# A change to a kernel

A Trainium2 kernel in Tile. Each change is traced through the code before it is run; then its result is given, and at the end why.

## The inputs

From the reference program:

~~~python
D_MODEL = 1024
BATCH = 1
SEQ = 256
DEPTH = 2
HEAD_DIM = 64
A_HEADS = 8
A_KV = 2
B_HEADS = 8
B_KV = 2
C_HEADS = 16
D_FF = 2816
GRID_W = 64
Q_BLOCK = 128
WINDOW = 128
NA_KH = 8
NA_KW = 16
ROPE_THETA = 10000.0
EPS = 1e-6
EVEN_IN = (A_HEADS + 2 * A_KV + B_HEADS + 2 * B_KV) * HEAD_DIM
EVEN_OUT = (A_HEADS + B_HEADS) * HEAD_DIM
ODD_IN = 3 * C_HEADS * HEAD_DIM
ODD_OUT = C_HEADS * HEAD_DIM
NEG_INF = -1e30
kernel_name = "hybrid_axial_window_neighbourhood_encoder"
_drawn_inputs = setup_inputs
def setup_inputs(seed: int = 0) -> dict:
    key = jax.random.key(seed)
    ks = iter(jax.random.split(key, 32))
    f32 = jnp.float32
    n_even = (DEPTH + 1) // 2
    n_odd = DEPTH // 2
    def w(shape, fan_in):
        return jax.random.normal(next(ks), shape, f32) * (fan_in ** -0.5)
    def gain(shape):
        return 1.0 + 0.1 * jax.random.normal(next(ks), shape, f32)
    return {
        "x": jax.random.normal(next(ks), (BATCH, SEQ, D_MODEL), f32),
        "ffn1_norm": gain((DEPTH, D_MODEL)),
        "ffn1_w_gate": w((DEPTH, D_MODEL, D_FF), D_MODEL),
        "ffn1_w_up": w((DEPTH, D_MODEL, D_FF), D_MODEL),
        "ffn1_w_down": w((DEPTH, D_FF, D_MODEL), D_FF),
        "mix_norm": gain((DEPTH, D_MODEL)),
        "ffn2_norm": gain((DEPTH, D_MODEL)),
        "ffn2_w_gate": w((DEPTH, D_MODEL, D_FF), D_MODEL),
        "ffn2_w_up": w((DEPTH, D_MODEL, D_FF), D_MODEL),
        "ffn2_w_down": w((DEPTH, D_FF, D_MODEL), D_FF),
        "even_w_in": w((n_even, D_MODEL, EVEN_IN), D_MODEL),
        "a_q_norm": gain((n_even, HEAD_DIM)),
        "a_k_norm": gain((n_even, HEAD_DIM)),
        "b_sink": 0.5 * jax.random.normal(next(ks), (n_even, B_HEADS), f32),
        "even_w_out": w((n_even, EVEN_OUT, D_MODEL), EVEN_OUT),
        "odd_w_qkv": w((n_odd, D_MODEL, ODD_IN), D_MODEL),
        "c_rel_bias": 0.1 * jax.random.normal(next(ks), (n_odd, C_HEADS, 2 * NA_KH - 1, 2 * NA_KW - 1), f32),
        "odd_w_out": w((n_odd, ODD_OUT, D_MODEL), ODD_OUT),
        "final_norm": gain((D_MODEL,)),
    }
def setup_inputs(seed=0):
    import zlib
    import numpy as np
    out = dict(_drawn_inputs(seed))
    spreads = {}
    factors = {'a_q_norm': 7.02, 'a_k_norm': 7.752, 'b_sink': 42.889, 'c_rel_bias': 3.317}
    for name, (base, spread) in spreads.items():
        noise = np.random.default_rng([zlib.crc32(name.encode()), seed]).standard_normal(out[name].shape)
        drawn = base * np.exp(spread * noise) if base else spread * noise
        out[name] = __import__('jax').numpy.asarray(drawn.astype(out[name].dtype))
    for name, factor in factors.items():
        out[name] = (out[name] * factor).astype(out[name].dtype)
    return out
~~~

## The kernel

This version passes the check below. Parts that the changes do not touch are left out, as marked.

~~~python
from contextlib import ExitStack
import numpy as np
import concourse.bass as bass
import concourse.tile as tile
from concourse import mybir
F32 = mybir.dt.float32
F32R = mybir.dt.float32r
BF16 = mybir.dt.bfloat16
AF = mybir.ActivationFunctionType
ALU = mybir.AluOpType
AX = mybir.AxisListType
PSUM = bass.MemoryType.PSUM
P = 128
T = 256
NT = 2
D = 1024
KD = D // P
FF = 2816
HD = 64
GRID_W = 64
ROWS = T // GRID_W
EPS = 1e-6
THETA = 10000.0
# ... lines 24 to 35 stand in the diff
        inv = f(THETA) ** (-np.arange(0, dim, 2, dtype=f) / f(dim))
        a = pos.astype(f)[:, None] * inv[None, :]
        return np.cos(a), np.sin(a)
    pos = np.arange(T)
    c1, s1 = angles(pos, HD)
# ... lines 41 to 46 left out
    tab = np.stack([ax_c, ax_s, ro_c, ro_s, ro_c * f(SCALE), ro_s * f(SCALE)], 1)
    tab = tab.reshape(NT, P, 6, HD).transpose(1, 0, 2, 3).reshape(P, NT * 6 * HD)
    ident = np.eye(P, dtype=f)
# ... lines 50 to 58 left out
    mats = np.concatenate([ident, far0, far1, near], 1)
# ... lines 60 to 63 left out
class Trunk:
    def __init__(self, ctx, tc, a, out):
        self.ctx, self.tc, self.nc, self.a, self.out = ctx, tc, tc.nc, a, out
        pool = lambda name, bufs, **kw: ctx.enter_context(tc.tile_pool(name=name, bufs=bufs, **kw))
        self.one = pool("one", 1)
# ... lines 69 to 78 stand in the diff
    def bank(self, tag):
        return self.acc.tile([P, 512], F32, tag=tag, name=self.name(tag))
    def t(self, shape, tag, bufs=1, dtype=F32):
        return self.ph.tile(shape, dtype, tag=tag, name=self.name(tag), bufs=bufs)
    def phase(self, body, *args):
        with self.tc.tile_pool(name=self.name("phase"), bufs=1, reuse_waits="tile") as self.ph:
            body(*args)
    def spawn(self, gen, wait=0):
        task = [wait, gen]
        self.tasks.append(task)
        return task
    def step(self, task):
        try:
            task[0] = next(task[1])
# ... lines 93 to 141 stand in the diff
        self.nc.vector.tensor_tensor(lo, src, hi.bitcast(F32), op=ALU.subtract)
    def rstd(self, ss, n, width):
        nc = self.nc
        v = self.two.tile([P, 16], F32, tag="var", name=self.name("var"))
        nc.vector.tensor_scalar(v[:, :n], ss, 1.0 / width, EPS, op0=ALU.mult, op1=ALU.add)
# ... lines 147 to 161 stand in the diff
        hi = self.one.tile([P, 4, P], F32R, tag=f"hT{tt}{half}h", name=self.name("th"))
        lo = self.one.tile([P, 4, P], F32R, tag=f"hT{tt}{half}l", name=self.name("tl"))
        for j in range(4):
            b = half * 4 + j
            nc.tensor.transpose(tb[:, j * P : (j + 1) * P], self.x[tt][:, b * P : (b + 1) * P], self.ident)
        for j in range(4):
            b = half * 4 + j
            g = self.gains[:, i * KD + b : i * KD + b + 1]
            sl = slice(j * P, (j + 1) * P)
            nc.scalar.activation(hi[:, j, :], tb[:, sl], AF.Copy, scale=g)
            nc.vector.scalar_tensor_tensor(
                lo[:, j, :], tb[:, sl], g, hi[:, j, :].bitcast(F32), op0=ALU.mult, op1=ALU.subtract
            )
# ... lines 175 to 186 stand in the diff
        for i in range(n):
            self.nc.tensor.transpose(tb[:, i * P : (i + 1) * P], src[:, i * P : (i + 1) * P], self.ident)
        dest += self.split_psum(tb, n, tag)
        yield from ()
    def split_psum(self, tb, n, tag):
        hi = self.t([P, n, P], f"{tag}h", 1, F32R)
        lo = self.t([P, n, P], f"{tag}l", 1, F32R)
# ... lines 194 to 224 stand in the diff
                nc.vector.scalar_tensor_tensor(
# ... lines 226 to 237 stand in the diff
        Y = [[self.bank(("o", "s", "pj")[tt + i // 2]) for i in range(len(parts[tt]))] for tt in range(NT)]
        def use(f, tt, i):
            while len(gT[tt]) <= f:
# ... lines 241 to 256 stand in the diff
                    ps = use(f, tt, i)
                self.add_to_x(tt, sl, ps, 0.5)
# ... lines 259 to 298 stand in the diff
        S = self.bank("s").rearrange("p (h k) -> p h k", h=2)
        for i in range(2):
            (qh, ql), (kh, kl) = qT[b0 + i], kT(b0 + i)
            nc.tensor.matmul(S[:, i, :], qh[sl], kh[sl], start=True, stop=False)
            nc.tensor.matmul(S[:, i, :], qh[sl], kl[sl], start=False, stop=False)
            nc.tensor.matmul(S[:, i, :], ql[sl], kh[sl], start=False, stop=not masked)
            if masked:
# ... lines 306 to 322 stand in the diff
            src = S
            nc.vector.tensor_reduce(m, S, axis=AX.X, op=ALU.max, negate=True)
        else:
            grid = lambda t: t.rearrange("p (m k) -> p m k", k=GRID_W)
            src = self.t([P, 2, T], "p", 4)
# ... lines 328 to 331 left out
            mm = m
            m = self.t([P, 2], "m2", 6)
            nc.vector.tensor_scalar(m, mm, -1.0, None, op0=ALU.mult)
        by = [1.0, 1.0]
        if scale is not None:
            by = scale(tt, b0, s)
            mm = m
# ... lines 339 to 360 stand in the diff
        r = self.t([P, 2], "r", 6)
# ... lines 362 to 368 stand in the diff
        t1 = self.t([P, heads, HD], f"t1_{heads}", 2)
        t2 = self.t([P, heads, HD], f"t2_{heads}", 2)
        def times(o, i, t):
            if r is None:
                nc.vector.tensor_tensor(o, i, t, op=ALU.mult)
            else:
                nc.vector.scalar_tensor_tensor(o, i, r, t, op0=ALU.mult, op1=ALU.mult)
        times(t1, x, b(C))
        for ax in range(axial):
            w = HD // axial
            for half in range(2):
                o = slice(ax * w + half * w // 2, ax * w + (half + 1) * w // 2)
                i = slice(ax * w + (1 - half) * w // 2, ax * w + (2 - half) * w // 2)
                times(t2[:, :, o], x[:, :, i], b(S)[:, :, o])
        if heads == 8:
            view = lambda t: t.rearrange("p (s j) d -> p s j d", s=2)
            for s in range(2):
# ... lines 386 to 400 stand in the diff
            "a": [[self.gtab[:, tt, i, :] for i in range(4)] for tt in range(NT)],
            "b": [[self.tab[:, tt, i, :] for i in (4, 5, 2, 3)] for tt in range(NT)],
        }
# ... lines 404 to 454 stand in the diff
                    self.finish(task)
                return qT[g][tt]
            return self.attend(
                q,
                lambda b: kT[g],
                lambda b, s, kc: vv[g][kc][:, s * HD : s * HD + HD],
                f"oT{g}",
                oT[g],
                EVEN_GAP[g],
# ... lines 464 to 493 stand in the diff
        for h in range(4):
            for j in range(2):
                off = (h0 + h) * 465 + (5 - j) * 31 - 48
                src = bass.AP(rel.tensor, rel.offset + off, [[1, 64], [31, 6], [1, 64]])
                nc.sync.dma_start(bias[64 * j : 64 * j + 64, h, :, :], src)
# ... lines 499 to 536 stand in the diff
                    if rs[tt] is None:
                        rs[tt] = self.t([P, 1], f"rs{tt}")
                        nc.vector.tensor_scalar(rs[tt], r, SCALE, None, op0=ALU.mult)
# ... lines 540 to 563 stand in the diff
        sq = self.one.tile([P, 512], F32, tag="sq", name=self.name("sq"))
        nc.scalar.activation(sq[:, : sl.stop - sl.start], x, AF.Square, accum_out=ss)
        nc.vector.tensor_tensor(x, x, self.last_gain[:, sl], op=ALU.mult)
        v = self.two.tile([P, 1], F32, tag="vpart", name=self.name("v"), bufs=4)
        more = EPS if sl.start == 0 else self.v
        nc.vector.tensor_scalar(v, ss, 1.0 / D, more, op0=ALU.mult, op1=ALU.add)
        self.v = v
        if sl.stop == D:
# ... lines 572 to 574 left out
            lo, hi = slice(0, 512), slice(512, 1024)
            nc.scalar.activation(self.x[tt][:, lo], self.x[tt][:, lo], AF.Copy, scale=r)
            nc.vector.tensor_scalar(self.x[tt][:, hi], self.x[tt][:, hi], r, None, op0=ALU.mult)
# ... lines 578 to 610 stand in the diff
        nc.sync.dma_start(self.tab, a["c_tab"].rearrange("p (t i d) -> p t i d", t=NT, i=6))
        m16 = one.tile([P, 3 * P], BF16, tag="m16", name="m16")
        nc.gpsimd.tensor_copy(m16, mats[:, 0 : 3 * P])
        self.ident16 = m16[:, 0:P]
        self.far = [m16[:, P : 2 * P], m16[:, 2 * P : 3 * P]]
        sink = one.tile([P, 8], F32, tag="sink", name="sink")
# ... lines 617 to 624 left out
        for tt in range(NT):
            for i in range(2):
                nc.gpsimd.tensor_tensor(self.gtab[:, tt, 2 * i, :], self.tab[:, tt, 0, :], gq[:, i, :], op=ALU.mult)
                for o in range(0, HD, 16):
                    n = o + 16 if o % 32 == 0 else o - 16
                    nc.gpsimd.tensor_tensor(
                        self.gtab[:, tt, 2 * i + 1, o : o + 16],
                        self.tab[:, tt, 1, o : o + 16],
# ... lines 633 to 647 stand in the diff
    "odd_w_qkv", "c_rel_bias", "odd_w_out", "final_norm",
]
def kernel(**inputs):
    import concourse.bacc as bacc
    from concourse.bass_utils import run_bass_kernel_spmd
# ... lines 653 to 655 left out
    given["c_rel_bias"] = np.ascontiguousarray(given["c_rel_bias"][..., ::-1])
    gains = [inputs[n][l] for l in range(2) for n in ("ffn1_norm", "mix_norm", "ffn2_norm")]
    given["gains"] = np.ascontiguousarray(np.stack(gains).reshape(6 * KD, P).T)
    for n, v in {**given, **constants()}.items():
        arrays[f"in_{n}"] = v
# ... lines 661 to 667 stand in the diff
~~~

## The check

Each version is built for the chip and then run in the instruction-level simulator with its race detector on. The run must end, and the outputs must be finite and agree with the reference within bounds. A version can fail by a data race, a semaphore race, a deadlock, NaN or inf, wrong values, a read of memory that it has not written, or a refusal by the build. The simulator fills memory that was never written with NaN and refuses most reads of bytes that still belong to an earlier tile. Tile gives a tile its slot at its first write; tiles of one tag take their slots in the order in which the code first writes them, while other ready work may be reordered; a deadlock over slots is found when the kernel is built. The race detector takes semaphore waits and drains, with what follows from them, as order. Queue order serves between TensorE's matmuls and transposes, except in the row-tile case below; on another engine it does not order a compute instruction's write after an earlier compute instruction's read, whatever the distance. It also counts as data races, when nothing orders them, two engines on one PSUM bank and 32-partition quadrant, reads included; two matmuls from different row tiles of one tiling mode into one bank and quadrant; and two Pool instructions in which different Q7 cores both read or both write the same 16 partitions, the cores being counted from each operand's start partition. A wait on an engine's compute instruction covers its earlier compute instructions. Most reads of SBUF or PSUM bytes last written under another tensor's name are refused, padding included.

## Change 1, to the kernel above

~~~diff
--- before.py
+++ after.py
@@ -24,12 +24,20 @@
 NEG = -1e30
 SCALE = HD ** -0.5
 FF_CHUNKS = [512, 512, 512, 512, 384, 384]
-UNIT = 2048
-SUB = 1024
+PIECES = 16
+AHEAD = 15
 HELD = 4
-X_WAIT, GLU_WAIT, KEY_WAIT, Q_WAIT, NAT_WAIT = 3, 3, {"a": 6, "b": 4}, 6, 4
+X_WAIT, R_WAIT, GLU_WAIT, NAT_WAIT, ROPE_WAIT = 2, 3, 2, 3, 4
+KA_WAITS = (2, 2)
+QA_WAIT = 3
 EVEN_GAP = {"a": 2, "b": 2}
-ODD_GAP = [4, 4]
+ODD_GAP = [3, 3]
+WARM = 8
+START = (8, 4, 5, 12)
+ORDERED = {mybir.EngineType.PE, mybir.EngineType.Activation, mybir.EngineType.DVE}
+class Piece:
+    def __init__(self, raw, uses, first):
+        self.raw, self.uses, self.first, self.parts = raw, uses, first, None
 def constants():
     f = np.float32
     def angles(pos, dim):
@@ -69,10 +77,11 @@
         self.two = pool("two", 2)
         self.ph = None
         self.raw = pool("raw", 3)
-        self.wp = pool("wp", 8)
+        self.wp = pool("wp", PIECES)
         self.acc = pool("acc", 2, space=PSUM)
         self.n = 0
         self.tasks = []
+        self.units, self.whole, self.queue, self.live = self.plan(), [], [], 0
     def name(self, s):
         self.n += 1
         return f"{s}_{self.n}"
@@ -93,49 +102,106 @@
         except StopIteration:
             self.tasks.remove(task)
             task[1] = None
+    def finish(self, task):
+        while task[1] is not None:
+            self.step(task)
     def tick(self):
         for task in list(self.tasks):
             task[0] -= 1
             if task[0] <= 0 and task[1] is not None:
                 self.step(task)
-    def finish(self, task):
-        while task[1] is not None:
-            self.step(task)
-    def weights(self, pieces, nk, w):
-        nc = self.nc
+        if self.live < AHEAD:
+            self.supply()
+    def plan(self):
+        a = self.a
+        def columns(w2d, spans, units=None):
+            w = sum(n for _, n in spans)
+            k = 0
+            for nk in units or [4, 4]:
+                pieces, o = [], 0
+                for c0, n in spans:
+                    src = w2d[k * P : (k + nk) * P, c0 : c0 + n].rearrange("(k p) n -> p k n", p=P)
+                    pieces.append(((slice(0, P), slice(0, nk), slice(o, o + n)), src))
+                    o += n
+                yield pieces, nk, w, [2]
+                k += nk
+        def ffn(n, l, stage):
+            c0 = 0
+            for w in FF_CHUNKS:
+                first = [1, 1, 2, 4] if stage == 0 and c0 == 0 else None
+                yield from columns(a[n + "_w_gate"][l], [(c0, w)], first)
+                yield from columns(a[n + "_w_up"][l], [(c0, w)])
+                c0 += w
+            for f in range(0, FF // P, 2):
+                src = a[n + "_w_down"][l][f * P : (f + 2) * P, :].rearrange("(k p) n -> p k n", p=P)
+                yield [(slice(0, P), src)], 2, D, [2, 3 if stage == 5 else 2]
+        def even():
+            w_in, w_out = a["even_w_in"][0], a["even_w_out"][0]
+            for spans in ([(512, 256), (1280, 256)], [(768, 512)], [(0, 512)]):
+                yield from columns(w_in, spans)
+            for g in (1, 0):
+                for nh in range(2):
+                    pieces = []
+                    for s in range(2):
+                        r0 = g * 512 + s * 256
+                        src = w_out[r0 : r0 + 256, nh * 512 : nh * 512 + 512].rearrange("(j p) n -> p j n", p=HD)
+                        pieces.append((slice(64 * s, 64 * s + 64), src))
+                    yield pieces, 4, 512, [2]
+        def odd():
+            w_qkv, w_out = a["odd_w_qkv"][0], a["odd_w_out"][0]
+            for g in range(2):
+                for i in (1, 0, 2):
+                    yield from columns(w_qkv, [(i * D + g * 512, 512)])
+            for g in range(2):
+                for nh in range(2):
+                    src = w_out[g * 512 : g * 512 + 512, nh * 512 : nh * 512 + 512].rearrange("(j p) n -> p j n", p=P)
+                    yield [(slice(0, P), src)], 4, 512, [2]
+        yield from ffn("ffn1", 0, 0)
+        yield from even()
+        yield from ffn("ffn2", 0, 2)
+        yield from ffn("ffn1", 1, 3)
+        yield from odd()
+        yield from ffn("ffn2", 1, 5)
+    def load(self):
+        unit = next(self.units, None)
+        if unit is None:
+            return
+        pieces, nk, w, uses = unit
         raw = self.raw.tile([P, nk, w], F32, tag="raw", name=self.name("raw"))
         for sl, src in pieces:
-            nc.sync.dma_start(raw[sl], src)
-        step = max(1, SUB // w)
-        parts = []
-        for k in range(0, nk, step):
-            m = min(step, nk - k)
-            hi = self.wp.tile([P, m, w], F32R, tag="hi", name=self.name("hi"))
-            lo = self.wp.tile([P, m, w], F32R, tag="lo", name=self.name("lo"))
-            nc.scalar.activation(hi, raw[:, k : k + m, :], AF.Copy)
-            nc.vector.tensor_tensor(lo, raw[:, k : k + m, :], hi.bitcast(F32), op=ALU.subtract)
-            parts += [(hi[:, i, :], lo[:, i, :]) for i in range(m)]
-        return parts
-    def columns(self, w2d, spans, unit=UNIT):
-        w = sum(n for _, n in spans)
-        nk = min(KD, unit // w)
-        if KD % nk:
-            nk = KD // 2
-        parts = []
-        for k in range(0, KD, nk):
-            pieces, o = [], 0
-            for c0, n in spans:
-                src = w2d[k * P : (k + nk) * P, c0 : c0 + n].rearrange("(k p) n -> p k n", p=P)
-                pieces.append(((slice(0, P), slice(0, nk), slice(o, o + n)), src))
-                o += n
-            parts += self.weights(pieces, nk, w)
-        return parts
-    def mm(self, ps, lh, w, first, last):
-        (h, l), (wh, wl) = lh, w
+            self.nc.sync.dma_start(raw[sl], src)
+        new = [
+            Piece(raw[:, k, c : min(c + 512, w)], uses[c // 512], k + c == 0) for k in range(nk) for c in range(0, w, 512)
+        ]
+        self.whole += new
+        self.queue += new
+    def supply(self):
+        if not self.whole:
+            return
+        piece = self.whole.pop(0)
+        if piece.first:
+            self.load()
+        w = piece.raw.shape[-1]
+        hi = self.wp.tile([P, w], F32R, tag="hi", name=self.name("hi"))
+        lo = self.wp.tile([P, w], F32R, tag="lo", name=self.name("lo"))
+        self.split(hi, lo, piece.raw)
+        piece.parts = (hi, lo)
+        self.live += 1
+    def take(self, n):
+        while len(self.queue) < n:
+            self.load()
+        got, self.queue = self.queue[:n], self.queue[n:]
+        return got
+    def mm(self, ps, lh, piece, first, last, sl=slice(None)):
+        while piece.parts is None:
+            self.supply()
+        (h, l), (wh, wl) = lh, (t[:, sl] for t in piece.parts)
         mm = self.nc.tensor.matmul
         mm(ps, h, wh, start=first, stop=False)
         mm(ps, h, wl, start=False, stop=False)
         mm(ps, l, wh, start=False, stop=last)
+        piece.uses -= 1
+        self.live -= piece.uses == 0
         self.tick()
     def split(self, hi, lo, src):
         self.nc.scalar.activation(hi, src, AF.Copy)
@@ -147,15 +213,16 @@
         r = self.two.tile([P, 16], F32, tag=f"rstd{n}", name=self.name("rstd"), bufs=4)
         nc.gpsimd.tensor_tensor(r[:, :n], v[:, :n], self.mhalf[:, :n], op=ALU.pow)
         return r
-    def row_rstd(self, tt):
+    def row_rstd(self, tt, dest):
         nc = self.nc
         ss = self.two.tile([P, 2], F32, tag="ss", name=self.name("ss"))
         for i in range(2):
             sq = self.one.tile([P, 512], F32, tag="sq", name=self.name("sq"))
             nc.scalar.activation(sq, self.x[tt][:, i * 512 : i * 512 + 512], AF.Square, accum_out=ss[:, i : i + 1])
+            yield 1
         s = self.two.tile([P, 1], F32, tag="s1", name=self.name("s1"))
         nc.vector.tensor_tensor(s, ss[:, 0:1], ss[:, 1:2], op=ALU.add)
-        return self.rstd(s, 1, D)[:, 0:1]
+        dest[tt] = self.rstd(s, 1, D)[:, 0:1]
     def prepare(self, tt, i, half, dest):
         nc = self.nc
         tb = self.bank("tp")
@@ -175,12 +242,11 @@
         dest += [(hi[:, j, :], lo[:, j, :]) for j in range(4)]
         yield from ()
     def ready(self, tt):
-        for task in self.prep[tt]:
+        for task in self.prep[tt][:2]:
             self.finish(task)
         return self.hT[tt]
     def rstd_of(self, tt):
-        if self.r[tt] is None:
-            self.r[tt] = self.row_rstd(tt)
+        self.finish(self.prep[tt][2])
         return self.r[tt]
     def split_T(self, src, n, tag, dest):
         tb = self.bank("tp")
@@ -194,31 +260,29 @@
         flat = lambda t: t.rearrange("p a b -> p (a b)")
         self.split(flat(hi), flat(lo), tb[:, : n * P])
         return [(hi[:, i, :], lo[:, i, :]) for i in range(n)]
-    def project(self, hT, w, tag):
+    def project(self, hT, pieces, tag):
         ps = self.bank(tag)
-        n = len(w)
+        n = len(pieces)
         for k in range(n):
-            self.mm(ps[:, : w[k][0].shape[-1]], hT[k], w[k], k == 0, k == n - 1)
+            self.mm(ps[:, : pieces[k].raw.shape[-1]], hT[k], pieces[k], k == 0, k == n - 1)
         return ps
     def add_to_x(self, tt, sl, ps, scale):
         self.nc.vector.scalar_tensor_tensor(
             self.x[tt][:, sl], ps, scale, self.x[tt][:, sl], op0=ALU.mult, op1=ALU.add
         )
-    def ffn(self, wg, wu, wd, first):
+    def ffn(self):
         nc = self.nc
         gT = [[], []]
         tasks = [[], []]
-        c0 = 0
         for ci, w in enumerate(FF_CHUNKS):
-            unit = 512 if first and ci == 0 else UNIT
-            G = self.columns(wg, [(c0, w)], unit)
+            G = self.take(KD)
             silu = []
             for tt in range(NT):
                 g = self.project(self.ready(tt), G, "s")
                 s = self.t([P, 512], "silu", 2)
                 nc.scalar.activation(s[:, :w], g[:, :w], AF.Silu, scale=self.rstd_of(tt))
                 silu.append(s)
-            U = self.columns(wu, [(c0, w)])
+            U = self.take(KD)
             for tt in range(NT):
                 u = self.project(self.hT[tt], U, "pj")
                 m = self.t([P, 512], "glu", 2)
@@ -226,12 +290,8 @@
                     m[:, :w], u[:, :w], self.r[tt], silu[tt][:, :w], op0=ALU.mult, op1=ALU.mult
                 )
                 tasks[tt].append(self.spawn(self.split_T(m, w // P, f"g{tt}_{ci}_", gT[tt]), GLU_WAIT))
-            c0 += w
         nf = FF // P
         W = {}
-        def rows(f0):
-            src = wd[f0 * P : (f0 + 2) * P, :].rearrange("(k p) n -> p k n", p=P)
-            W[f0], W[f0 + 1] = self.weights([(slice(0, P), src)], 2, D)
         parts = [[slice(0, 512), slice(512, 1024)] for _ in range(NT)]
         if self.stage == 6:
             parts[1] = [slice(0, 512), slice(512, 768), slice(768, 1024)]
@@ -241,16 +301,16 @@
                 self.finish(tasks[tt].pop(0))
             sl = parts[tt][i]
             ps = Y[tt][i][:, : sl.stop - sl.start]
-            self.mm(ps, gT[tt][f], (W[f][0][:, sl], W[f][1][:, sl]), f == 0, f == nf - 1)
+            at = slice(sl.start % 512, (sl.stop - 1) % 512 + 1)
+            self.mm(ps, gT[tt][f], W[f][sl.start // 512], f == 0, f == nf - 1, at)
             return ps
-        for f in range(0, nf - HELD, 2):
-            rows(f)
-            for j in range(2):
-                for tt in range(NT):
-                    for i in range(len(parts[tt])):
-                        use(f + j, tt, i)
-        for f in range(nf - HELD, nf, 2):
-            rows(f)
+        for f in range(nf - HELD):
+            W[f] = self.take(2)
+            for tt in range(NT):
+                for i in range(len(parts[tt])):
+                    use(f, tt, i)
+        for f in range(nf - HELD, nf):
+            W[f] = self.take(2)
         for tt in range(NT):
             for i, sl in enumerate(parts[tt]):
                 for f in range(nf - HELD, nf):
@@ -259,40 +319,36 @@
                 self.after(tt, sl)
     def attend(self, qT, kT, v, tag, dest, gap, sink=None, bias=None, scale=None):
         steps = [(tt, b0, s) for tt in range(NT) for b0 in (0, 2) for s in range(2)]
-        S, pT, O = {}, {}, {}
-        def scores(n):
-            if n < len(steps):
-                tt, b0, s = steps[n]
-                S[n] = self.scores(tt, b0, s, qT(tt), kT, sink is not None)
-                S[n] = self.softmax(S[n], tt, b0, s, sink, bias, scale)
-        def weigh(n):
-            tt, b0, _ = steps[n]
-            if b0 == 0:
-                O[tt] = self.bank("o")
-            for i in range(2):
-                for kc in range(2):
-                    for s in range(2):
-                        self.nc.tensor.matmul(
-                            O[tt][64 * s : 64 * s + 64, (b0 + i) * P : (b0 + i + 1) * P],
-                            v(b0 + i, s, kc),
-                            pT[n + s][:, i, kc, :],
-                            start=(kc == 0),
-                            stop=(kc == 1),
-                        )
-            if b0 == 2:
-                dest[tt] = self.split_psum(O[tt], 4, f"{tag}{tt}")
-        scores(0)
-        yield gap
-        scores(1)
-        yield gap
-        for n in range(len(steps)):
-            pT[n] = self.transposed(S[n])
-            scores(n + 2)
+        n = len(steps)
+        p, sums, pT, O = {}, {}, {}, {}
+        for i in range(n + 4):
+            if 0 <= i - 1 < n:
+                self.normalise(p[i - 1], *sums[i - 1])
+            if 0 <= i - 2 < n:
+                pT[i - 2] = self.transposed(p[i - 2])
+            if i < n:
+                tt, b0, s = steps[i]
+                S = self.scores(tt, b0, s, qT(tt), kT, sink is not None)
+                p[i], *sums[i] = self.exps(S, tt, b0, s, sink, bias, scale)
+            if i >= 4 and i % 2 == 0:
+                tt, b0, _ = steps[i - 4]
+                if b0 == 0:
+                    O[tt] = self.bank("o")
+                self.weigh(O[tt], b0, v, pT[i - 4], pT[i - 3])
+                if b0 == 2:
+                    dest[tt] = self.split_psum(O[tt], 4, f"{tag}{tt}")
             yield gap
-            if n % 2 == 0 and n > 0:
-                weigh(n - 2)
-        yield gap
-        weigh(len(steps) - 2)
+    def weigh(self, O, b0, v, *pT):
+        for i in range(2):
+            for kc in range(2):
+                for s in range(2):
+                    self.nc.tensor.matmul(
+                        O[64 * s : 64 * s + 64, (b0 + i) * P : (b0 + i + 1) * P],
+                        v(b0 + i, s, kc),
+                        pT[s][:, i, kc, :],
+                        start=(kc == 0),
+                        stop=(kc == 1),
+                    )
     def scores(self, tt, b0, s, qT, kT, masked):
         nc = self.nc
         sl = slice(64 * s, 64 * s + 64)
@@ -306,17 +362,7 @@
                 far = 1 - tt
                 nc.tensor.matmul(S[:, i, far * P : far * P + P], self.ident16, self.far[tt], start=False, stop=True)
         return S
-    def transposed(self, p):
-        nc = self.nc
-        tb = self.bank("tp")
-        for i in range(2):
-            for kc in range(2):
-                o = (i * 2 + kc) * P
-                nc.tensor.transpose(tb[:, o : o + P], p[:, i, kc * P : kc * P + P], self.ident)
-        pt = self.t([P, 2, 2, P], "pt", 4)
-        nc.scalar.activation(pt.rearrange("p a b c -> p (a b c)"), tb, AF.Copy)
-        return pt
-    def softmax(self, S, tt, b0, s, sink, bias, scale):
+    def exps(self, S, tt, b0, s, sink, bias, scale):
         nc = self.nc
         m = self.t([P, 2], "m", 6)
         if bias is None:
@@ -339,22 +385,26 @@
             m = self.t([P, 2], "m2", 6)
             nc.vector.tensor_tensor(m, mm, by, op=ALU.mult)
             by = [by[:, i : i + 1] for i in range(2)]
+        e = None
         if sink is not None:
             sk = sink[:, s * 4 + b0 : s * 4 + b0 + 2]
             es = self.t([P, 2], "es", 6)
             nc.vector.scalar_tensor_tensor(es, sk, -1.0, m, op0=ALU.mult, op1=ALU.min)
             m = es
+            t = self.t([P, 2], "es2", 6)
+            nc.vector.tensor_tensor(t, sk, m, op=ALU.add)
+            e = self.t([P, 2], "es3", 6)
+            nc.scalar.activation(e, t, AF.Exp)
         p = src if bias is not None else self.t([P, 2, T], "p", 4)
         sums = self.t([P, 2], "sums", 6)
         for i in range(2):
             nc.scalar.activation(
                 p[:, i, :], src[:, i, :], AF.Exp, bias=m[:, i : i + 1], scale=by[i], accum_out=sums[:, i : i + 1]
             )
-        if sink is not None:
-            t = self.t([P, 2], "es2", 6)
-            nc.vector.tensor_tensor(t, sk, m, op=ALU.add)
-            e = self.t([P, 2], "es3", 6)
-            nc.scalar.activation(e, t, AF.Exp)
+        return p, sums, e
+    def normalise(self, p, sums, e):
+        nc = self.nc
+        if e is not None:
             tot = self.t([P, 2], "tot", 6)
             nc.vector.tensor_tensor(tot, sums, e, op=ALU.add)
             sums = tot
@@ -362,7 +412,16 @@
         nc.vector.reciprocal(r, sums)
         for i in range(2):
             nc.vector.tensor_scalar(p[:, i, :], p[:, i, :], r[:, i : i + 1], None, op0=ALU.mult)
-        return p
+    def transposed(self, p):
+        nc = self.nc
+        tb = self.bank("tp")
+        for i in range(2):
+            for kc in range(2):
+                o = (i * 2 + kc) * P
+                nc.tensor.transpose(tb[:, o : o + P], p[:, i, kc * P : kc * P + P], self.ident)
+        pt = self.t([P, 2, 2, P], "pt", 4)
+        nc.scalar.activation(pt.rearrange("p a b c -> p (a b c)"), tb, AF.Copy)
+        return pt
     def rope(self, dst, x, heads, axial, C, S, r=None):
         nc = self.nc
         b = lambda t: t.unsqueeze(1).to_broadcast([P, heads, HD])
@@ -386,15 +445,16 @@
                 nc.vector.tensor_tensor(dst[:, :, s, :], view(t1)[:, s], view(t2)[:, s], op=ALU.add)
         else:
             nc.vector.tensor_tensor(dst, t1, t2, op=ALU.add)
-    def head_rstd(self, x, n, r):
-        nc = self.nc
+    def squares(self, x, n, r):
         sq = self.t([P, n, HD], f"sq{n}", 2)
         flat = lambda t: t.rearrange("p a b -> p (a b)")
-        nc.scalar.activation(flat(sq), flat(x), AF.Square, scale=r)
+        self.nc.scalar.activation(flat(sq), flat(x), AF.Square, scale=r)
+        return sq
+    def head_rstd(self, sq, n):
         ss = self.t([P, n], f"ssq{n}", 2)
-        nc.vector.tensor_reduce(ss, sq, axis=AX.X, op=ALU.add)
-        return self.rstd(ss, n, HD)
-    def even(self, w_in, w_out, sink):
+        self.nc.vector.tensor_reduce(ss, sq, axis=AX.X, op=ALU.add)
+        return self.rstd(ss, n, HD)[:, :n]
+    def even(self, sink):
         nc = self.nc
         flat = lambda t: t.rearrange("p a b -> p (a b)")
         tab = {
@@ -404,51 +464,46 @@
         axial = {"a": 2, "b": 1}
         kT = {g: (self.t([P, T], f"kT{g}h", 1, F32R), self.t([P, T], f"kT{g}l", 1, F32R)) for g in "ab"}
         vv = {g: [self.t([P, P], f"v{g}{tt}") for tt in range(NT)] for g in "ab"}
+        qT = {g: [[], []] for g in "ab"}
+        oT = {g: [None, None] for g in "ab"}
+        by = [None, None]
         made = {"a": [], "b": []}
-        def key_T(g, tt, kr):
+        def keys(g, tt, ps, r):
+            o = 256 if g == "b" else 0
+            x = ps[:, o : o + P].rearrange("p (a b) -> p a b", a=2)
+            kr = self.t([P, 2, HD], f"kr{g}", 2)
+            nc.scalar.activation(vv[g][tt], ps[:, o + P : o + 2 * P], AF.Copy, scale=r)
+            if g == "a":
+                sq = self.squares(x, 2, r)
+                yield KA_WAITS[0]
+                n = self.head_rstd(sq, 2)
+                yield KA_WAITS[1]
+                k = self.t([P, 2, HD], "ka", 2)
+                nc.vector.scalar_tensor_tensor(
+                    k, x, r, n.unsqueeze(2).to_broadcast([P, 2, HD]), op0=ALU.mult, op1=ALU.mult
+                )
+                self.rope(kr, k, 2, axial[g], *tab[g][tt][2:])
+            else:
+                self.rope(kr, x, 2, axial[g], *tab[g][tt][2:], r)
+            yield 2
             tb = self.bank("tp")
             nc.tensor.transpose(tb[:, :P], flat(kr), self.ident)
             sl = slice(tt * P, tt * P + P)
             self.split(kT[g][0][:, sl], kT[g][1][:, sl], tb[:, :P])
-            yield from ()
-        W = self.columns(w_in, [(512, 256), (1280, 256)])
-        for tt in range(NT):
-            ps = self.project(self.ready(tt), W, "pj")
-            r = self.rstd_of(tt)
-            for g, o in (("b", 256), ("a", 0)):
-                x = ps[:, o : o + P].rearrange("p (a b) -> p a b", a=2)
-                kr = self.t([P, 2, HD], f"kr{g}", 2)
-                if g == "a":
-                    n = self.head_rstd(x, 2, r)
-                    k = self.t([P, 2, HD], "ka", 2)
-                    nc.vector.scalar_tensor_tensor(
-                        k, x, r, n[:, :2].unsqueeze(2).to_broadcast([P, 2, HD]), op0=ALU.mult, op1=ALU.mult
-                    )
-                    self.rope(kr, k, 2, axial[g], *tab[g][tt][2:])
-                else:
-                    self.rope(kr, x, 2, axial[g], *tab[g][tt][2:], r)
-                nc.scalar.activation(vv[g][tt], ps[:, o + P : o + 2 * P], AF.Copy, scale=r)
-                made[g].append(self.spawn(key_T(g, tt, kr), KEY_WAIT[g]))
-        qT = {g: [[], []] for g in "ab"}
-        by = [None, None]
-        def queries(g, c0, task):
-            W = self.columns(w_in, [(c0, 512)])
-            for tt in range(NT):
-                ps = self.project(self.hT[tt], W, "pj")
-                x = ps.rearrange("p (a b) -> p a b", a=8)
-                r = self.r[tt]
-                qr = self.t([P, 4, 2, HD], "qr", 2)
-                if g == "a":
-                    self.rope(qr, x, 8, axial[g], *tab[g][tt][:2])
-                    n = self.head_rstd(x, 8, r)
-                    by[tt] = self.t([P, 8], f"by{tt}")
-                    nc.vector.tensor_scalar(by[tt], n[:, :8], r, None, op0=ALU.mult)
-                else:
-                    self.rope(qr, x, 8, axial[g], *tab[g][tt][:2], r)
-                made[g].append(
-                    self.spawn(self.split_T(qr.rearrange("p j s d -> p (j s d)"), 4, f"qT{g}{tt}", qT[g][tt]), Q_WAIT)
-                )
-        oT = {g: [None, None] for g in "ab"}
+        def queries(g, tt, ps, r):
+            x = ps.rearrange("p (a b) -> p a b", a=8)
+            qr = self.t([P, 4, 2, HD], "qr", 2)
+            if g == "a":
+                sq = self.squares(x, 8, r)
+                self.rope(qr, x, 8, axial[g], *tab[g][tt][:2])
+                yield QA_WAIT
+                n = self.head_rstd(sq, 8)
+                by[tt] = self.t([P, 8], f"by{tt}")
+                nc.gpsimd.tensor_scalar(by[tt], n, r, 1.0, op0=ALU.mult, op1=ALU.mult)
+            else:
+                self.rope(qr, x, 8, axial[g], *tab[g][tt][:2], r)
+                yield ROPE_WAIT
+            yield from self.split_T(qr.rearrange("p j s d -> p (j s d)"), 4, f"qT{g}{tt}", qT[g][tt])
         def heads(g):
             def q(tt):
                 for task in made[g][: 3 + tt]:
@@ -464,30 +519,37 @@
                 sink=sink if g == "b" else None,
                 scale=(lambda tt, b, s: by[tt][:, s * 4 + b : s * 4 + b + 2]) if g == "a" else None,
             )
-        def rows(g, nh):
-            pieces = []
-            for s in range(2):
-                r0 = "ab".index(g) * 512 + s * 256
-                src = w_out[r0 : r0 + 256, nh * 512 : nh * 512 + 512].rearrange("(j p) n -> p j n", p=HD)
-                pieces.append((slice(64 * s, 64 * s + 64), src))
-            return self.weights(pieces, 4, 512)
-        queries("b", 768, None)
-        tb = self.spawn(heads("b"), 8)
-        queries("a", 0, None)
-        self.finish(tb)
-        ta = self.spawn(heads("a"), 0)
-        self.out_proj([oT["b"], oT["a"]], [tb, ta], lambda i, nh: rows("ba"[i], nh))
-    def out_proj(self, oT, tasks, rows):
+        def both():
+            yield from heads("b")
+            yield from heads("a")
+        W = self.take(KD)
+        for tt in range(NT):
+            ps = self.project(self.ready(tt), W, "pj")
+            for g in "ba":
+                made[g].append(self.spawn(keys(g, tt, ps, self.rstd_of(tt)), 0))
+                self.step(made[g][-1])
+        attention = None
+        for g in "ba":
+            W = self.take(KD)
+            for tt in range(NT):
+                ps = self.project(self.hT[tt], W, "pj")
+                made[g].append(self.spawn(queries(g, tt, ps, self.r[tt]), 0))
+                self.step(made[g][-1])
+                if attention is None:
+                    attention = self.spawn(both(), ROPE_WAIT + 2)
+        self.out_proj([oT["b"], oT["a"]], attention)
+    def out_proj(self, oT, attention):
         for g in range(2):
-            W = [rows(g, nh) for nh in range(2)]
+            W = self.take(8)
             for tt in range(NT):
                 while oT[g][tt] is None:
-                    self.step(tasks[g])
+                    self.step(attention)
                 for nh in range(2):
                     sl = slice(nh * 512, nh * 512 + 512)
-                    self.add_to_x(tt, sl, self.project(oT[g][tt], W[nh], "pj"), 1.0)
+                    self.add_to_x(tt, sl, self.project(oT[g][tt], W[nh * 4 : nh * 4 + 4], "pj"), 1.0)
                     if g == 1:
                         self.after(tt, sl)
+        self.finish(attention)
     def bias_table(self, rel, h0):
         nc = self.nc
         bias = self.t([P, 4, 6, GRID_W], "bias", 3)
@@ -499,38 +561,48 @@
         flat = bias.rearrange("p h m k -> p (h m) k")
         nc.gpsimd.tensor_tensor(flat, flat, self.near.unsqueeze(1).to_broadcast([P, 24, GRID_W]), op=ALU.add)
         return bias
-    def odd(self, w_qkv, rel, w_out):
-        nc = self.nc
-        oT, tasks = [[None, None], [None, None]], []
+    def odd(self, rel):
+        nc = self.nc
+        oT, made, groups = [[None, None], [None, None]], [[], []], []
         rs = [None, None]
+        def natural(i, tt, ps, dst):
+            nat = self.t([P, 512], "nat", 2)
+            nc.scalar.activation(nat, ps, AF.Copy, scale=rs[tt] if i == 0 else self.r[tt])
+            yield NAT_WAIT
+            if i == 0:
+                yield from self.split_T(nat, 4, *dst)
+                return
+            tb = self.bank("tp")
+            for b in range(4):
+                nc.tensor.transpose(tb[:, b * P : (b + 1) * P], nat[:, b * P : (b + 1) * P], self.ident)
+            sl = slice(tt * P, tt * P + P)
+            self.split(dst[0][:, :, sl], dst[1][:, :, sl], tb.rearrange("p (b t) -> p b t", b=4))
+        def heads(g, qT, kT, vv, bias):
+            def q(tt):
+                for task in made[g][: 3 + tt]:
+                    self.finish(task)
+                return qT[tt]
+            return self.attend(
+                q,
+                lambda b: (kT[0][:, b, :], kT[1][:, b, :]),
+                lambda b, s, kc: vv[kc][:, (2 * b + s) * HD : (2 * b + s + 1) * HD],
+                f"ot{g}_",
+                oT[g],
+                ODD_GAP[g],
+                bias=lambda tt, b, s: bias[b // 2][:, 2 * (b % 2) + s, 2 - 2 * tt : 6 - 2 * tt, ::-1],
+            )
+        def both():
+            yield from groups[0]
+            while len(groups) == 1:
+                yield 1
+            yield from groups[1]
         for g in range(2):
             bias = [self.bias_table(rel, g * 8 + 4 * i) for i in range(2)]
-            qT, made = [[], []], []
+            qT = [[], []]
             kT = [self.t([P, 4, T], f"okT{i}", 2, F32R) for i in range(2)]
             vv = [self.t([P, 512], f"ov{tt}", 2) for tt in range(NT)]
-            def key_T(tt, nat, kT):
-                tb = self.bank("tp")
-                for b in range(4):
-                    nc.tensor.transpose(tb[:, b * P : (b + 1) * P], nat[:, b * P : (b + 1) * P], self.ident)
-                sl = slice(tt * P, tt * P + P)
-                self.split(kT[0][:, :, sl], kT[1][:, :, sl], tb.rearrange("p (b t) -> p b t", b=4))
-                yield from ()
-            def start(qT, kT, vv, bias, made, g):
-                def q(tt):
-                    for task in made[: 3 + tt]:
-                        self.finish(task)
-                    return qT[tt]
-                return self.attend(
-                    q,
-                    lambda b: (kT[0][:, b, :], kT[1][:, b, :]),
-                    lambda b, s, kc: vv[kc][:, (2 * b + s) * HD : (2 * b + s + 1) * HD],
-                    f"ot{g}_",
-                    oT[g],
-                    ODD_GAP[g],
-                    bias=lambda tt, b, s: bias[b // 2][:, 2 * (b % 2) + s, 2 - 2 * tt : 6 - 2 * tt, ::-1],
-                )
             for i in (1, 0, 2):
-                W = self.columns(w_qkv, [(i * D + g * 512, 512)])
+                W = self.take(KD)
                 for tt in range(NT):
                     ps = self.project(self.ready(tt), W, "pj")
                     r = self.rstd_of(tt)
@@ -540,24 +612,21 @@
                     if i == 2:
                         nc.scalar.activation(vv[tt], ps, AF.Copy, scale=r)
                         continue
-                    nat = self.t([P, 512], "nat", 2)
-                    nc.scalar.activation(nat, ps, AF.Copy, scale=rs[tt] if i == 0 else r)
-                    gen = self.split_T(nat, 4, f"oqT{g}{tt}", qT[tt]) if i == 0 else key_T(tt, nat, kT)
-                    made.append(self.spawn(gen, NAT_WAIT))
+                    dst = (f"oqT{g}{tt}", qT[tt]) if i == 0 else kT
+                    made[g].append(self.spawn(natural(i, tt, ps, dst), 0))
+                    self.step(made[g][-1])
                 if i == 0:
-                    if g == 1:
-                        self.finish(tasks[0])
-                    tasks.append(self.spawn(start(qT, kT, vv, bias, made, g), 4))
-        def rows(g, nh):
-            src = w_out[g * 512 : g * 512 + 512, nh * 512 : nh * 512 + 512].rearrange("(j p) n -> p j n", p=P)
-            return self.weights([(slice(0, P), src)], 4, 512)
-        self.out_proj(oT, tasks, rows)
+                    groups.append(heads(g, qT, kT, vv, bias))
+                    if g == 0:
+                        attention = self.spawn(both(), NAT_WAIT + 2)
+        self.out_proj(oT, attention)
     def after(self, tt, sl):
         nc = self.nc
         if self.stage < 6:
-            self.next_prep[tt].append(
-                self.spawn(self.prepare(tt, self.stage, sl.start // 512, self.next_hT[tt]), X_WAIT)
-            )
+            half = sl.start // 512
+            self.next_prep[tt].append(self.spawn(self.prepare(tt, self.stage, half, self.next_hT[tt]), X_WAIT))
+            if half == 1:
+                self.next_prep[tt].append(self.spawn(self.row_rstd(tt, self.next_r), R_WAIT))
             return
         x = self.x[tt][:, sl]
         ss = self.two.tile([P, 1], F32, tag="sspart", name=self.name("ss"), bufs=4)
@@ -578,33 +647,46 @@
             nc.scalar.dma_start(out[:, lo], self.x[tt][:, lo])
             nc.sync.dma_start(out[:, hi], self.x[tt][:, hi])
     def next_stage(self):
-        self.hT, self.prep, self.r = self.next_hT, self.next_prep, [None, None]
-        self.next_hT, self.next_prep = [[], []], [[], []]
+        self.hT, self.prep, self.r = self.next_hT, self.next_prep, self.next_r
+        self.next_hT, self.next_prep, self.next_r = [[], []], [[], []], [None, None]
         self.stage += 1
     def run(self):
         nc, a, one = self.nc, self.a, self.one
+        zeros = one.tile([P, 512], F32, tag="sq", name="zeros")
+        nc.vector.memset(zeros, 0.0)
+        zeros = zeros.bitcast(BF16)[:, 0:512]
+        for _ in range(WARM):
+            nc.tensor.matmul(self.bank("tp"), zeros[:, :P], zeros, start=True, stop=True)
         self.mhalf = one.tile([P, 16], F32, tag="mhalf", name="mhalf")
         nc.gpsimd.memset(self.mhalf, -0.5)
         mats = one.tile([P, 3 * P + GRID_W], F32, tag="mats", name="mats")
         self.ident = mats[:, 0:P]
         self.near = mats[:, 3 * P :]
         self.gains = one.tile([P, 6 * KD], F32, tag="gains", name="gains")
-        nc.sync.dma_start(mats[:, 0:P], a["c_mats"][:, 0:P])
         self.x = [one.tile([P, D], F32, tag=f"x{tt}", name=f"x{tt}") for tt in range(NT)]
         xin = a["x"].rearrange("b s d -> (b s) d")
-        for tt in range(NT):
-            for i in range(2):
-                sl = slice(i * 512, i * 512 + 512)
-                nc.sync.dma_start(self.x[tt][:, sl], xin[tt * P : tt * P + P, sl])
-                if tt == 0 and i == 0:
-                    nc.sync.dma_start(self.gains, a["gains"])
+        def load_x(tt, half):
+            sl = slice(half * 512, half * 512 + 512)
+            nc.sync.dma_start(self.x[tt][:, sl], xin[tt * P : tt * P + P, sl])
+        nc.sync.dma_start(mats[:, 0:P], a["c_mats"][:, 0:P])
+        load_x(0, 0)
+        nc.sync.dma_start(self.gains, a["gains"])
+        load_x(0, 1)
+        self.load()
+        self.load()
+        load_x(1, 0)
+        load_x(1, 1)
         self.stage = 0
-        self.next_hT, self.next_prep = [[], []], [[], []]
+        self.next_hT, self.next_prep, self.next_r = [[], []], [[], []], [None, None]
         for tt in range(NT):
             for half in range(2):
                 self.after(tt, slice(half * 512, half * 512 + 512))
         self.next_stage()
-        self.phase(self.ffn, a["ffn1_w_gate"][0], a["ffn1_w_up"][0], a["ffn1_w_down"][0], True)
+        for half in range(2):
+            self.finish(self.prep[0][half])
+            self.supply()
+        self.prep[0][2][0], self.prep[1][0][0], self.prep[1][1][0], self.prep[1][2][0] = START
+        self.phase(self.ffn)
         self.next_stage()
         nc.sync.dma_start(mats[:, P:], a["c_mats"][:, P:])
         self.tab = one.tile([P, NT, 6, HD], F32, tag="tab", name="tab")
@@ -633,15 +715,15 @@
                         gq[:, i, n : n + 16],
                         op=ALU.mult,
                     )
-        self.phase(self.even, a["even_w_in"][0], a["even_w_out"][0], sink)
+        self.phase(self.even, sink)
         self.next_stage()
-        self.phase(self.ffn, a["ffn2_w_gate"][0], a["ffn2_w_up"][0], a["ffn2_w_down"][0], False)
+        self.phase(self.ffn)
         self.next_stage()
-        self.phase(self.ffn, a["ffn1_w_gate"][1], a["ffn1_w_up"][1], a["ffn1_w_down"][1], False)
+        self.phase(self.ffn)
         self.next_stage()
-        self.phase(self.odd, a["odd_w_qkv"][0], a["c_rel_bias"][0], a["odd_w_out"][0])
+        self.phase(self.odd, a["c_rel_bias"][0])
         self.next_stage()
-        self.phase(self.ffn, a["ffn2_w_gate"][1], a["ffn2_w_up"][1], a["ffn2_w_down"][1], False)
+        self.phase(self.ffn)
 _INS = [
     "x", "ffn1_w_gate", "ffn1_w_up", "ffn1_w_down", "ffn2_w_gate", "ffn2_w_up", "ffn2_w_down",
     "even_w_in", "a_q_norm", "a_k_norm", "b_sink", "even_w_out",
@@ -661,7 +743,7 @@
         args[n] = nc.dram_tensor(f"in_{n}", v.shape, mybir.dt.from_np(v.dtype), kind="ExternalInput").ap()
     out = nc.dram_tensor("out_0", (1, T, D), F32, kind="ExternalOutput").ap()
     with tile.TileContext(nc, schedule_with_timeline_sim=True) as tc, ExitStack() as ctx:
-        ctx.enter_context(tc.manual_schedule(engines={mybir.EngineType.PE}))
+        ctx.enter_context(tc.manual_schedule(engines=ORDERED))
         Trunk(ctx, tc, args, out).run()
     r = run_bass_kernel_spmd(nc, [arrays], core_ids=[0])
     return r.results[0]["out_0"]
~~~

### Trace

1. Hunks in order.
 - Constants: `PIECES = 16`, `AHEAD = 15`, new waits, `ODD_GAP = [3, 3]`, and `ORDERED` (PE, ACT, DVE).
 - Init: `wp` gets 16 slots per tag.
 - Weights: `plan`, `load`, `supply` and `take` replace `weights` and `columns`; `mm` supplies, counts uses and ticks.
 - `row_rstd` becomes a task. `ready` and `rstd_of` index `prep[tt]`.
 - `ffn` takes pieces, with `at` slicing them.
 - `attend` becomes a loop of n + 4 trips. `softmax` splits into `exps` and `normalise`.
 - `even`: `keys` and `queries` become generators, `both()` chains the groups, and `by` moves to Pool.
 - `out_proj` has one attention task.
 - `odd`: `natural`, `heads`, `both()`.
 - `after` and `run`: the rstd task, warm matmuls on tags `sq` and `tp`, preloading, `START`.
 - Kernel: three engines in program order.

2. Space. The old `hi` was [P, 2, 512] fp32, 4 KiB, times 8; the new one is [P, 512], 2 KiB, times 16. Both give 32 KiB per tag. `raw` stays at 8 KiB times 3. No growth there.

3. Can `supply` want a 17th `wp` slot? `tick` supplies only under `self.live < AHEAD`, so it ends at 15 at most. The forced path `while piece.parts is None` runs when every later piece is unsupplied too, so only earlier pieces of the same group are live: 7 of 8 in a projection, fewer than 8 with `HELD`, fewer than 8 in `out_proj`. The last use is emitted before `self.live -= piece.uses == 0`, so each release precedes the new write in program order.

4. Use counts. Projections use a piece once per tt, hence `[2]`. In the last FFN `parts[1]` has three slices, and `768 // 512 = 1`, so the second half is used 1 + 2 = 3 times, as `3 if stage == 5` says. `at` for 768..1024 gives 256..512; for 512..768 it gives 0..256. Both are right.

5. Do planned units arrive in the order taken? Even: K/V spans, then 768 (b), then 0 (a), then w_out for g = 1, 0, matching "ba". Odd: (1, 0, 2) per group, then w_out. Each take matches.

6. `raw` has three slots. Supplying the first piece of unit k loads unit k+2, whose slot was unit k-1's, already split. An extra load by `take` would make a DMA wait on a later split, but SP is not in `ORDERED` and no split that it waits on needs that DMA. No cycle appears.

7. rstd tasks. `after` appends half 0, half 1, then the rstd task, so `prep[tt][2]` exists. `ss` has two slots for two tasks. `zeros` on tag `sq` is written by the memset, read by the warm matmuls, then released before the first square.

8. Does a suspended `keys` hold its `pj` bank too long? For "a", the last read of `ps` comes at tick 4 after the spawn. The bank returns two projections later, at least 8 ticks on. It closes. `queries` reads `ps` wholly before its first yield.

9. The `attend` loop. Trip 2 makes pT[0], trip 3 pT[1], trip 4 pT[2], and then `weigh(..., pT[0], pT[1])`. Trip 10 uses pT[6] and pT[7], made at trips 8 and 9. At most four `pt` tiles are live. `p` is transposed two trips later, within 4 slots. `S` is consumed by `exps` in its own trip.

10. Even timing, in ticks (one per `mm`, 8 per projection) from the attention spawn with wait 6. Trip i of "b" is at 6 + 2i; trip 4 is at 14, after queries b1 is appended at 8. The "a" heads start at 30, while queries a0 and a1 are appended at 16 and 24, so `made["a"][: 3 + tt]` is complete. `vv` was written before. `by[tt]` is written inside the finished task. Its Pool `tensor_scalar` has SBUF operands only, each core on its own partitions.

11. Odd, group 0. Is `vv` written before `weigh` reads it? `heads(...)` is built at i == 0, before the V projection (i == 2). The spawn has wait `NAT_WAIT + 2` = 5, so trip i is at tick 5 + 3i and trip 4 at 17. V tt=0 ends at tick 8, and V tt=1 at 16, followed by `nc.scalar.activation(vv[tt], ps, ...)`. The weighing at 17 comes one tick after. Group 0 is in order by a single tick.

12. Odd, group 1, same question. Group 0's trip 11 is at 5 + 33 = 38, and the generator resumes at 41. Meanwhile V of g=0 ends at 16, K of g=1 at 32, and Q of g=1 at 48, after which `groups.append(...)` runs. From 41 to 48 the task meets `while len(groups) == 1: yield 1`. At tick 49, the first `mm` of group 1's V projection, it enters `yield from groups[1]` and runs trip 0; `q(0)` finishes both key tasks and query task 0.

13. From there the gap is 3: trip 1 at 52, trip 2 at 55, trip 3 at 58, trip 4 at 61. V tt=0 covers ticks 49 to 56, and vv[0] is written after 56. V tt=1 covers 57 to 64, and vv[1] is written only after 64. Trip 4 at tick 61 calls `self.weigh(O[tt], b0, v, ...)`, whose kc loop reads `vv[kc]` for kc = 0 and 1. So the matmul reads `vv[1]`, group 1's new `ov1` tile, before any instruction has written it.

14. Could anything delay this? `supply` and `load` do not tick, generators never call `mm`, and nothing else changes the attention task's counter. No guard like `made[g]` covers vv, since the V branch uses `continue` and spawns no task. Tracking derives dependencies from earlier accesses, and here the write is emitted after the read, so no wait can order them rightly. The tile's slot also comes at its first write, which has not occurred.

15. Remaining places. The fourth `bias` tile waits for group 0's bias[0], through DMA and Pool only, and DVE needs it later. `out_proj` steps attention only after all of group 1's projections.

16. Weighing. The fault in steps 12 and 13 is fixed by Python emission order and present on every schedule: group 1's first weighing reads the second V tile three ticks too early. The forecast is a read of a tile never written. A build-time refusal or a deadlock on the missing slot is the less likely form of the same fault.

Verdict before the run: it reads memory that it has not written, or goes out of bounds (chance of passing: 5 in 100).

### Result

The version read memory that it had not written, or went out of bounds.

~~~text
RuntimeError: Attempt to read data for sbuf tensor ov1_1829_7228 (id: 1619) accessed memory that's potentially conflicting with
  - g0_4_h_1517_5971 (line 91, 
~~~

## Trying a fix

Steps 12 and 13 found this fault: ov1_1829_7228 is group 1's second V tile, likely still over g0_4_h_1517_5971 from the previous phase; the message is cut there. Group 1's first weighing must follow tick 64, and its gap in ODD_GAP sets that.

~~~diff
--- before.py
+++ after.py
@@ -32,5 +32,5 @@
 QA_WAIT = 3
 EVEN_GAP = {"a": 2, "b": 2}
-ODD_GAP = [3, 3]
+ODD_GAP = [3, 4]
 WARM = 8
 START = (8, 4, 5, 12)
~~~

Group 1 still starts at tick 49, and trip 4 moves from 61 to 65, one tick after the V projection ends and its activation is emitted. Group 0 keeps the same one-tick margin. Trip 10 falls at 89, inside the output projection, which steps the attention if needed. No tile or bank is added. The remaining risk is a later fault in the odd or last phase that this read hid. Chance of passing: 82 in 100.

The patched version passed the check.

The pass agrees with the count: with gap 4, trip 4 of group 1 falls at tick 65, after the V projection that ends at 64. The count for trip 10 needs a correction: after tick 88 `out_proj` finds `oT[1][1]` still `None` and steps the attention itself, so trip 10 runs before tick 89. The patch cures the fault and gives up only group 1's shorter gap. No guard ties the weighing to V, so both groups keep a margin of one tick. The patched version was not run on a chip.

## Why change 1 failed

The deciding rule comes from the code and the message: a read emitted before its writer has no earlier write to wait for. Before the change, each group's `weigh` first ran at tick 24 of a fresh spawn with wait 4 and gap 4, against V complete after 16. A chip would be harmed too (not run): the overview page of the Trainium skill orders engines only by semaphores, so the matmul would take stale bytes as V.

The trace in hindsight. The forecast was right, with the real cause. Steps 12 and 13 decided it, and the patched version, which moves only group 1's gap, bears them out. Step 11 holds as well: group 0 clears by one tick. The result settles step 16's doubt about the form: the build completed, and the read was refused over another tile's bytes. No deciding step rested on left-out lines. No second fault showed.

To carry over. When a cooperative task is chained behind another, and so can enter earlier relative to the projections, count ticks from its entry to each operand's write for every group. A guard on queries and keys does not cover values.
